# A change to a kernel

A Trainium2 kernel in raw Bass. Each change is traced through the code before it is run; then its result is given, and at the end why.

## The inputs

From the reference program:

~~~python
D_MODEL = 1024
BATCH = 1
SEQ = 256
DEPTH = 2
HEAD_DIM = 64
N_HEADS = D_MODEL // HEAD_DIM
N_HEADS_A = N_HEADS // 2
N_KV_A = N_HEADS_A // 4
N_HEADS_B = N_HEADS - N_HEADS_A
D_FF = 4 * D_MODEL
GRID_W = 64
AXIAL_THETA = 10000.0
ROPE_THETA = 500000.0
ROPE_DIM = HEAD_DIM // 4
BLOCK_Q = 128
DILATED_PATTERNS = ((128, 1), (512, 4), (2048, 16))
NORM_EPS = 1e-6
NEG_INF = -1e30
QA_W = N_HEADS_A * HEAD_DIM
KVA_W = N_KV_A * HEAD_DIM
QB_W = N_HEADS_B * HEAD_DIM
IN_W = QA_W + 2 * KVA_W + 3 * QB_W
MIX_W = QA_W + QB_W
D_A = D_MODEL // 2
HEAD_A = 64
N_HEADS_A_2 = D_A // HEAD_A
LORA_DECAY = 64
LORA_ICLR = 64
LORA_GATE = 128
N_DIR = 2
C_RWKV = 3 * D_A + N_DIR * LORA_DECAY + N_DIR * LORA_ICLR + LORA_GATE
RWKV_SPLITS = [D_A, 2 * D_A, 3 * D_A, 3 * D_A + N_DIR * LORA_DECAY,
               3 * D_A + N_DIR * LORA_DECAY + N_DIR * LORA_ICLR]
DECAY_SCALE = math.exp(-0.5)
GN_EPS = 64e-5
HEAD_B = 64
D_B = D_MODEL // 2
N_HEADS_B_2 = D_B // (2 * HEAD_B)
def setup_inputs(seed=0):
    out = dict(first_inputs(seed))
    for name, value in second_inputs(seed + 1).items():
        if name != "x":
            out[name + "_2"] = value
    return out
def setup_inputs(seed=0):
    import zlib
    import numpy as np
    out = dict(_drawn_inputs(seed))
    spreads = {}
    factors = {'q_norm': 4.014,
     'k_norm': 4.505,
     'out_norm_b': 2.768,
     'norm_ffn1_2': 4.372,
     'ln_x_g_2': 23.565,
     'ln_x_b_2': 21.74,
     'q_gain_2': 8.0,
     'k_gain_2': 8.0,
     'subln_g_2': 15.478,
     'norm_ffn2_2': 5.373}
    for name, (base, spread) in spreads.items():
        noise = np.random.default_rng([zlib.crc32(name.encode()), seed]).standard_normal(out[name].shape)
        drawn = base * np.exp(spread * noise) if base else spread * noise
        out[name] = __import__('jax').numpy.asarray(drawn.astype(out[name].dtype))
    for name, factor in factors.items():
        out[name] = (out[name] * factor).astype(out[name].dtype)
    return out
~~~

## The kernel

This version passes the check below. Parts that the changes do not touch are left out, as marked.

~~~python
from contextlib import ExitStack
import concourse.bass as bass
from concourse import mybir
F32 = mybir.dt.float32
ALU = mybir.AluOpType
ACT = mybir.ActivationFunctionType
AX = mybir.AxisListType
P = 128
S = 256
D = 1024
DT = D // P
NORM_EPS = 1e-6
BANK = 512
SLOT = 4096
class Core:
    def __init__(self, nc, ctx):
        self.nc = nc
        self.psum = ctx.enter_context(nc.psum_tensor("psum", [P, 8, BANK], F32))
        self.slots = [ctx.enter_context(nc.sbuf_tensor(f"weight_slot{s}", [P, SLOT], F32)) for s in range(2)]
        self.xT = ctx.enter_context(nc.sbuf_tensor("xT", [P, DT, S], F32))
        self.hT = ctx.enter_context(nc.sbuf_tensor("hT", [P, DT, S], F32))
        self.scratch = ctx.enter_context(nc.sbuf_tensor("scratch", [P, 2 * DT, S], F32))
        self.sq, self.root = self.scratch[:, 0:DT, :], self.scratch[:, DT:2 * DT, :]
        self.rstd = ctx.enter_context(nc.sbuf_tensor("rstd", [P, S], F32))[:, :]
        self.square_sum = ctx.enter_context(nc.sbuf_tensor("square_sum", [P, S], F32))[:, :]
        self.eps = ctx.enter_context(nc.sbuf_tensor("eps", [P, 4], F32))
        self.used = []
    def sem(self, name):
        s = self.nc.alloc_semaphore(name)
        self.used.append(s)
        return s
# ... lines 32 to 47 left out
def in_pairs(eng, n_chunks, first_slot, chunk, unrolled=0, after=0):
    pairs = n_chunks // 2
    begin, looped = after // 2, max(pairs - unrolled - after // 2, 0)
    def one(c, turn, place):
        chunk(c, turn, (first_slot + place) % 2)
    if looped > 1:
        with eng.Fori(0, looped) as i:
            one(2 * i + 2 * begin, i + begin, 0)
            one(2 * i + 2 * begin + 1, i + begin, 1)
        begin += looped
    for i in range(begin, pairs):
        one(2 * i, i, 0)
        one(2 * i + 1, i, 1)
# ... lines 61 to 67 stand in the diff
        self.landed = [core.sem(f"{name}_landed{s}") for s in range(2)]
# ... lines 69 to 77 stand in the diff
            sp.dma_start(dst, src).then_inc(self.landed[slot], 16)
    def prefetch(self, sp):
# ... lines 80 to 152 stand in the diff
    squared_dve = core.sem(f"{name}_squared_dve")
    summed = core.sem(f"{name}_summed")
    rooted = core.sem(f"{name}_rooted")
    inverted = core.sem(f"{name}_inverted")
    sq, root = core.sq, core.root
    n = len(groups)
    with nc.Block() as block:
        @block.sync
        def _(sp):
            if loads is not None:
                loads(sp)
        @block.gpsimd
        def _(pool):
            if beside is not None:
                beside.pool(pool, 4)
        @block.scalar
        def _(act):
            for g in groups:
                a, b = g[0], g[(len(g) - 1) // 2]
                act.activation(sq[:, a - groups[0][0]:b + 1 - groups[0][0], :], src[:, a:b + 1, :],
                               ACT.Square).then_inc(squared_act, 1)
            if beside is not None:
                beside.act(act, 2)
            for i in range(n):
                act.wait_ge(summed, i + 1)
                act.activation(root[:, i, :], core.psum[:, i, 0:S], ACT.Sqrt, bias=core.eps[:, 0:1],
                               scale=1.0 / width).then_inc(rooted, 1)
            if beside is not None:
                beside.act(act, 2)
        @block.tensor
        def _(pe):
# ... lines 184 to 186 left out
            for i, g in enumerate(groups):
# ... lines 188 to 195 left out
                last.then_inc(summed, 1)
# ... lines 197 to 199 left out
        def _(dve):
            for g in groups:
                if len(g) > 1:
                    a, b = g[(len(g) - 1) // 2 + 1], g[-1]
                    dve.tensor_tensor(sq[:, a - groups[0][0]:b + 1 - groups[0][0], :], src[:, a:b + 1, :],
                                      src[:, a:b + 1, :], ALU.mult).then_inc(squared_dve, 1)
            for i, g in enumerate(groups):
                dve.wait_ge(rooted, i + 1)
                dve.reciprocal(root[:, i, :], root[:, i, :]).then_inc(inverted, 1)
                dve.wait_ge(inverted, i + 1)
                for t in g:
                    dve.scalar_tensor_tensor(dst[:, t, :], src[:, t, :], gains(t), root[:, i, :],
                                             ALU.mult, ALU.mult)
def open_layer(core, name, load_params, gain, first_stream, later=(), at_hand=()):
    nc = core.nc
    landed = core.sem(f"{name}_landed")
    with nc.Block() as block:
        @block.sync
        def _(sp):
            for dst, src in load_params:
                sp.dma_start(dst, src).then_inc(landed, 16)
            first_stream.prefetch(sp)
            for dst, src, sem in later:
                sp.dma_start(dst, src).then_inc(sem, 16)
            sp.wait_ge(landed, 16 * len(load_params))
            for sem, value in at_hand:
                sp.wait_ge(sem, value)
        @block.scalar
        def _(act):
            act.activation(core.sq[:, :, :], core.xT[:], ACT.Square)
        @block.vector
        def _(dve):
            dve.wait_ge(landed, 16 * len(load_params))
            for t in range(DT):
                dve.tensor_scalar(core.hT[:, t, :], core.xT[:, t, :], gain[:, t:t + 1], None, ALU.mult)
def scaled_tiles(core, dst, n_tiles, extra=None):
    def dve_chunk(dve, c, turn, slot, banks, ready, act_done):
        for j in range(n_tiles):
            ready(j)
            last = dve.tensor_tensor(dst[:, bass.ds(c * n_tiles + j, 1), :], banks[j].unsqueeze(1),
                                     core.rstd.unsqueeze(1), ALU.mult)
        if extra is not None:
            extra(dve, c)
        return last
    return dve_chunk
def adding(core, name, n_tiles, scale, gain=None):
    if gain is None:
        def dve_chunk(dve, c, turn, slot, banks, ready, act_done):
            for j in range(n_tiles):
                ready(j)
                at = core.xT[:, bass.ds(c * n_tiles + j, 1), :]
                last = dve.scalar_tensor_tensor(at, banks[j].unsqueeze(1), scale, at, ALU.mult, ALU.add)
            return last
        return {"act_chunk": None, "dve_chunk": dve_chunk}, None
    added = core.sem(f"{name}_added")
    summed = core.sem(f"{name}_squares_summed")
    def opening(dve):
        dve.memset(core.square_sum, 0.0).then_inc(summed, 1)
    def dve_chunk(dve, c, turn, slot, banks, ready, act_done):
        for j in range(n_tiles):
            ready(j)
            at = core.xT[:, bass.ds(c * n_tiles + j, 1), :]
            dve.scalar_tensor_tensor(at, banks[j].unsqueeze(1), scale, at, ALU.mult, ALU.add).then_inc(added, 1)
        for j in range(n_tiles):
            dve.wait_ge(added, c * n_tiles + j + 1)
            last = dve.tensor_scalar(core.hT[:, bass.ds(c * n_tiles + j, 1), :],
                                     core.xT[:, bass.ds(c * n_tiles + j, 1), :],
                                     gain[:, bass.ds(c * n_tiles + j, 1)], None, ALU.mult)
        for j in range(n_tiles):
            dve.wait_ge(act_done, n_tiles * turn + j + 1)
            dve.wait_ge(summed, c * n_tiles + j + 1)
            dve.tensor_tensor(core.square_sum, core.square_sum, core.sq[:, slot * n_tiles + j, :], ALU.add)\
               .then_inc(summed, 1)
        return last
    def act_chunk(act, c, turn, slot, banks, ready, act_done):
        for j in range(n_tiles):
# ... lines 276 to 282 stand in the diff
        return core.slots[s][:, 0:k_tiles * cols].rearrange("p (k n) -> p k n", n=cols)
    def load(c, s):
        return [(slot_view(s), view[layer, :, :, bass.ts(c, cols)])]
    def tiles(s):
        return [[(slot_view(s)[:, k, j * P:(j + 1) * P], src[:, k, :]) for k in range(k_tiles)]
                for j in range(cols // P)]
    return Stream(core, name, n_chunks, load, tiles, act_chunk, dve_chunk, **options)
class Background:
    def __init__(self, core, name, first_slot, n_chunks, load, pieces):
        self.core, self.first_slot, self.load, self.pieces, self.n_chunks = core, first_slot, load, pieces, n_chunks
        self.landed = [core.sem(f"{name}_landed{s}") for s in range(2)]
        self.made, self.copied, self.scaled = (core.sem(f"{name}_{x}") for x in ("made", "copied", "scaled"))
        self.n_loads = len(load(0, 0))
        self.at = {"pe": 0, "act": 0, "pool": 0}
    def issue(self, sp, c, slot):
        for dst, src in self.load(c, slot):
            sp.dma_start(dst, src).then_inc(self.landed[slot], 16)
    def release_slot(self, sp, c):
        sp.wait_ge(self.made, max(i for i, piece in enumerate(self.pieces) if piece[0] == c - 2) + 1)
    def reload(self, sp, c):
        self.release_slot(sp, c)
        self.issue(sp, c, (self.first_slot + c) % 2)
    def pe(self, pe, n):
        for i in range(self.at["pe"], self.at["pe"] + n):
            c, products, _ = self.pieces[i]
            slot = (self.first_slot + c) % 2
            if i == 0 or self.pieces[i - 1][0] != c:
                pe.wait_ge(self.landed[slot], 16 * self.n_loads * (c // 2 + 1))
            if i >= 2:
                pe.wait_ge(self.copied, i - 1)
            products = products(slot)
# ... lines 314 to 323 left out
    def pool(self, pool, n):
        for i in range(self.at["pool"], self.at["pool"] + n):
            out = self.pieces[i][2]
            pool.wait_ge(self.copied, i + 1)
            pool.tensor_tensor(out, out, self.core.rstd, ALU.mult).then_inc(self.scaled, 1)
        self.at["pool"] += n
HD = 64
A_TILES = range(0, 5)
VA_TILE = 5
QB_TILE, KB_TILE, VB_TILE = 6, 10, 14
PROJ_TILES = 18
def window_projection(core, w_in, layer, proj, first_slot):
# ... lines 336 to 338 left out
    def load(c, s):
        first = (QB_TILE + 4 * c) * P
        return [(slot_view(s), view[layer, :, :, first:first + 4 * P])]
    def products(j):
# ... lines 343 to 345 left out
def rope_stage(core, proj, values, k_swapped, cst, beside, next_stream):
# ... lines 347 to 355 left out
    tiles = [(t, "A", t < 4) for t in A_TILES] + [(t, "B", t < KB_TILE) for t in range(QB_TILE, VB_TILE)]
# ... lines 357 to 359 left out
        def _(sp):
            for c in range(2):
                beside.release_slot(sp, 3 + c)
                next_stream.issue(sp, c, (next_stream.first_slot + c) % 2)
# ... lines 364 to 396 left out
        def _(act):
            def store(i):
                act.wait_ge(turned, i + 1)
                act.activation(values[:, :, i * P:(i + 1) * P],
                               core.psum[:, 4 + i % 2, 0:S].rearrange("p (k c) -> p k c", k=2),
                               ACT.Copy).then_inc(stored, 1)
            beside.act(act, 6)
            store(0)
            act.wait_ge(keys_swapped, 1)
            act.activation(k_swapped[:, :], core.psum[:, 5, 0:S], ACT.Copy).then_inc(keys_copied, 1)
            beside.act(act, 2)
            for i in range(1, len(v_tiles)):
                store(i)
# ... lines 410 to 425 left out
        def _(dve):
            for i, (t, kind, is_q) in enumerate(tiles):
                sin = cst[f"sin{kind}{'q' if is_q else 'k'}"]
                dve.wait_ge(swapped, i + 1)
                if i >= 2:
                    dve.wait_ge(rotated, i - 1)
                dve.tensor_tensor(core.root[:, i % 2, :], core.psum[:, i % 4, 0:S], sin, ALU.mult)\
                   .then_inc(by_sin, 1)
                dve.wait_ge(by_sin, i + 1)
                dve.wait_ge(by_cos, i + 1)
                dve.tensor_tensor(proj[:, t, :], proj[:, t, :], core.root[:, i % 2, :], ALU.add)\
                   .then_inc(rotated, 1)
def attention_stage(core, proj, values, k_swapped, yT, cst, work):
# ... lines 439 to 444 left out
    inverted = core.sem("att_inverted")
# ... lines 446 to 467 left out
    def before(h):
        return sum(is_biased(i) for i in range(h + 1))
    with nc.Block() as block:
# ... lines 471 to 529 left out
        def _(dve):
# ... lines 531 to 534 left out
            def peak(h):
# ... lines 536 to 539 left out
                if is_biased(h):
                    dve.tensor_tensor(biased_s[:, h % DEEP, :, :], scores, cst["window"], ALU.add)\
                       .then_inc(biased, 1)
                    dve.wait_ge(biased, before(h))
                    scores = biased_s[:, h % DEEP, :, :]
                dve.tensor_reduce(negmax[:, h % DEEP, :], scores, AX.X, ALU.max, negate=True).then_inc(maxed, 1)
            def normalize(h):
                dve.wait_ge(exped, 2 * (h + 1))
                dve.reciprocal(sums[:, h % DEEP, :], sums[:, h % DEEP, :]).then_inc(inverted, 1)
                dve.wait_ge(inverted, h + 1)
# ... lines 550 to 560 left out
class Pack:
    def __init__(self):
        self.at, self.width = {}, 0
# ... lines 564 to 581 left out
def first_block(core, layers, w):
    nc = core.nc
    ctx = ExitStack()
    with ctx:
        def sb(name, shape):
            return ctx.enter_context(nc.sbuf_tensor(name, shape, F32))
# ... lines 588 to 594 left out
        core.ones = cst["ones"]
        proj = sb("proj", [P, PROJ_TILES, S])
        yT = sb("yT", [P, DT, S])
        uT = sb("uT", [P, 32, S])
# ... lines 599 to 609 left out
            def _(sp):
                sp.dma_start(core.xT[:], w["x"]).then_inc(x_landed, 16)
                sp.dma_start(consts[:], w["first_consts"]).then_inc(start_loads, 16)
                sp.dma_start(final[:], w["final_norm"]).then_inc(start_loads, 16)
                sp.wait_ge(x_landed, 16)
            @block.vector
            def _(dve):
                dve.memset(core.eps[:, 0:1], NORM_EPS)
                dve.memset(core.eps[:, 1:2], GN_EPS)
        share = core.second_consts.shape[1] // layers
        assert share * layers == core.second_consts.shape[1]
        with nc.Fori(0, layers) as layer:
            def relu_scaled(dve, c, turn, slot, banks, ready, act_done):
                for j in range(4):
                    ready(j)
                    if j == 0:
                        dve.wait_ge(squared[slot], turn + 1)
                    last = dve.scalar_tensor_tensor(relu[:, slot, j, :], banks[j], 0.0, core.rstd, ALU.max, ALU.mult)
# ... lines 628 to 630 left out
            def squares(act, c, turn, slot, banks, ready, act_done):
                for j in range(4):
                    if j < 3:
                        act.wait_ge(scaled[slot], 3 * turn + j + 1)
                    else:
                        act.wait_ge(up.evacuated[slot], turn + 2)
                    last = act.activation(uT[:, bass.ds(c * 4 + j, 1), :], relu[:, slot, j, :].unsqueeze(1),
                                          ACT.Square)
                last.then_inc(squared[slot], 1)
            scaled = [core.sem(f"up_scaled{s}") for s in range(2)]
            squared = [core.sem(f"up_squared{s}") for s in range(2)]
            def up_opening(dve):
                for s in range(2):
                    dve.sem_inc(squared[s], 1)
            out_adds, out_opening = adding(core, "out", 2, 1.0, par["norm2"])
            down_adds, _ = adding(core, "down", 1, 1.0)
            project = plain_stream(core, "proj", w["w_in"][:, :, 0:QB_TILE * P], layer, DT, 2, 384, core.hT,
                                   dve_chunk=scaled_tiles(core, proj, 3))
# ... lines 649 to 655 stand in the diff
                         core.second_landed)], [(start_loads, 32)])
            project.run(then=window_project, squares=[core.sq[:, t, :] for t in range(DT)])
            norm_stage(core, "qk_norm", proj, proj,
                       lambda t: par["q_norm" if t < 4 else "k_norm"][:, 0:1],
                       [[t] for t in A_TILES], cst["head_ones"], HD, lambda sp: window_project.reload(sp, 2),
                       window_project)
            rope_stage(core, proj, values, k_swapped, cst, window_project, out)
# ... lines 663 to 671 stand in the diff
        core.close_layer()
        core.release()
F2 = 2816
F2T = F2 // P
G_DIRS = 2
R_TILE, K_TILE, V_TILE, DW_TILE, DA_TILE, DG_TILE = 0, 4, 8, 12, 13, 14
DQ_TILE, DK_TILE, DV_TILE = 15, 19, 23
PT = 27
# ... lines 680 to 684 left out
def second_params():
    p = Pack()
    for name, n in (("norm_ffn1", DT), ("norm_mix", DT), ("norm_ffn2", DT), ("mu", 15), ("w0", 8), ("a0", 8),
# ... lines 688 to 691 left out
def second_consts():
    p = Pack()
    for name, n in (("ident", P), ("ones", P), ("head_ones", P), ("alibi", 4 * 2 * S), ("keep", 2 * 2 * P),
# ... lines 695 to 697 left out
def swiglu_streams(core, name, w_gate_up, w_down, layer, uT, work, gain=None):
    view = w_gate_up.rearrange("l (k p) (b n) -> l p k b n", p=P, b=2)
    gated = core.sem(name + "_gated")
    scaled = core.sem(name + "_scaled")
    def slot_view(s):
        return core.slots[s][:].rearrange("p (k b n) -> p k b n", k=DT, b=2)
    def load(c, s):
        return [(slot_view(s)[:, :, b, :], view[layer, :, :, b, bass.ts(c, 256)]) for b in range(2)]
    def tiles(s):
        return [[(slot_view(s)[:, k, b, j * P:(j + 1) * P], core.hT[:, k, :]) for k in range(DT)]
                for j in range(2) for b in range(2)]
    def act_chunk(act, c, turn, slot, banks, ready, act_done):
        for j in range(2):
            act.wait_ge(scaled, 2 * c + j + 1)
            act.activation(work[:, slot, 2 + j, :], work[:, slot, j, :], ACT.Sigmoid).then_inc(act_done, 1)
    def dve_chunk(dve, c, turn, slot, banks, ready, act_done):
        gate, sigmoid = work[:, slot, 0:2, :], work[:, slot, 2:4, :]
        up = core.sq[:, 2 * slot:2 * slot + 2, :]
        for j in range(2):
# ... lines 717 to 733 stand in the diff
    HEADS = 4
    QK_NORM, TURN_V, LAMBDA, HEAD, OUT_NORM = 0, 11, 15, 18, 38
    BEATS = OUT_NORM + 7
    def __init__(self, core, pT, oT, cst, par, b):
        self.core, self.pT, self.oT, self.cst, self.par, self.b = core, pT, oT, cst, par, b
        self.squared = core.sem("diff_squared")
        self.summed = core.sem("diff_summed")
        self.rooted = core.sem("diff_rooted")
        self.inverted = core.sem("diff_inverted")
# ... lines 743 to 772 left out
    def pe(self, pe, k):
        core, b = self.core, self.b
        item = self.norm_item(k, 1)
        if item:
            n, _, _, matrix, _ = item
            pe.wait_ge(self.squared, n + 1)
            if n >= 2:
                pe.wait_ge(self.rooted, n - 1)
            pe.matmul(core.psum[:, 6 + n % 2, 0:S], matrix, core.square_sum, start=True, stop=True)\
              .then_inc(self.summed, 1)
        j = k - self.TURN_V
        if 0 <= j < self.HEADS:
            pe.wait_ge(self.rooted, 8)
# ... lines 786 to 823 left out
    def act(self, act, k):
        core, b = self.core, self.b
        item = self.norm_item(k, 0)
        if item:
            n, src, _, _, _ = item
            if n >= 1:
                act.wait_ge(self.summed, n)
            if n >= 8:
                act.wait_ge(self.stored, 2 * self.HEADS)
            act.activation(core.square_sum, src, ACT.Square).then_inc(self.squared, 1)
        item = self.norm_item(k, 2)
        if item:
            n, _, _, _, width = item
            act.wait_ge(self.summed, n + 1)
            if n >= 2:
                act.wait_ge(self.normed, n - 1)
            act.activation(b["root"][:, n % 2, :], core.psum[:, 6 + n % 2, 0:S], ACT.Sqrt, bias=core.eps[:, 0:1],
                           scale=1.0 / width).then_inc(self.rooted, 1)
# ... lines 842 to 851 left out
        if part == 1:
            for m in range(2):
                act.wait_ge(self.maxed, 2 * j + m + 1)
                for qt in range(2):
                    act.activation(b["probs"][:, m, qt, :], b["probs"][:, m, qt, :], ACT.Exp,
                                   bias=b["negmax"][:, m, qt:qt + 1],
# ... lines 858 to 867 left out
    def dve(self, dve, k):
        core, b, par, lam = self.core, self.b, self.par, self.b["lam"]
        item = self.norm_item(k, 3)
        if item:
            n, src, gain, _, _ = item
            root = b["root"][:, n % 2, :]
            dve.wait_ge(self.rooted, n + 1)
            dve.reciprocal(root, root).then_inc(self.inverted, 1)
            dve.wait_ge(self.inverted, n + 1)
# ... lines 877 to 900 left out
        if part == 2:
# ... lines 902 to 904 left out
            dve.reciprocal(sums[:, :, :], sums[:, :, :]).then_inc(self.sums_ready, 1)
# ... lines 906 to 916 left out
def token_mixer(core, pT, mixed, mu):
    step = core.sem("shift_steps")
    n_steps = [0]
    def mix(dve, part):
        a, b = 5 * part, 5 * part + 5
        def then(ins):
# ... lines 923 to 935 left out
def diff_projection(core, w_in, layer, pT, first_slot):
# ... lines 937 to 939 left out
    def load(c, s):
        first = (DQ_TILE + 4 * c) * P
        return [(slot_view(s), view[layer, :, :, first:first + 4 * P])]
    def products(j):
# ... lines 944 to 946 left out
def scan_inputs_stage(core, pT, b, cst, par, mix, beside):
# ... lines 948 to 963 left out
    with nc.Block() as block:
# ... lines 965 to 992 left out
        def _(sp):
            beside.reload(sp, 2)
        @block.gpsimd
        def _(pool):
            beside.pool(pool, 4)
            pool.wait_ge(scanned, 1)
            pool.tensor_tensor(b["decay"][:, :, :, :], b["sum"][:, :, :, :], b["decay"][:, :, :, :], ALU.subtract)
            beside.pool(pool, 4)
        @block.scalar
        def _(act):
# ... lines 1003 to 1005 left out
            for i, (kind, g, n) in enumerate(items):
                beside.act(act, pieces_at.get(i, 0))
                if i == 16:
                    act.wait_ge(mixed, 2)
                    for n_k in range(4):
                        key, gain = pT[:, K_TILE + n_k, :], par["k_k"][:, n_k:n_k + 1]
                        act.activation(core.sq[:, n_k, :], key, ACT.Square, scale=gain).then_inc(keyed, 1)
                        act.activation(b["kk"][:, n_k, :], key, ACT.Copy, scale=gain).then_inc(keyed, 1)
# ... lines 1014 to 1017 left out
                else:
                    dst, bias = (b["decay"], par["w0"]) if kind == "decay" else (b["rate"], par["a0"])
# ... lines 1020 to 1068 left out
def scan_operands_stage(core, pT, b, cst, beside):
# ... lines 1070 to 1086 left out
    BANKS = 6
    with nc.Block() as block:
        @block.gpsimd
        def _(pool):
            for g in range(2):
                pool.wait_ge(exped, 3 * g + 3)
                pool.tensor_tensor(b["key"][:, g], b["key"][:, g], b["sum"][:, g], ALU.mult).then_inc(keys_fed, 1)
            beside.pool(pool, 4)
# ... lines 1095 to 1150 left out
def chunk_stage(core, b, cst, bufs, diff):
# ... lines 1152 to 1187 left out
    with nc.Block() as block:
        @block.tensor
        def _(pe):
# ... lines 1191 to 1197 left out
            for rnd, (tt, j) in enumerate(rounds):
                for at, name in enumerate(steps):
                    for g in range(2):
# ... lines 1201 to 1221 left out
                        elif name == "turn":
                            for q in range(4):
                                product(b["key"], tt, j, g, q, 3 * g + q % 2)
                            pe.wait_ge(dve_took, count(by_dve, "products", rnd, g))
# ... lines 1226 to 1314 left out
        def _(dve):
            n_steps = [0]
            def then(ins):
# ... lines 1318 to 1356 left out
def state_stage(core, b, cst, par, oT, gates, next_stream):
# ... lines 1358 to 1365 left out
    rooted = core.sem("outputs_rooted")
# ... lines 1367 to 1373 left out
    with nc.Block() as block:
        @block.sync
        def _(sp):
            for c in range(2):
                gates.issue(sp, c, (gates.first_slot + c) % 2)
            for c in range(2, gates.n_chunks):
                gates.reload(sp, c)
            for c in range(2):
                gates.release_slot(sp, gates.n_chunks + c)
                next_stream.issue(sp, c, (next_stream.first_slot + c) % 2)
        @block.gpsimd
        def _(pool):
            gates.pool(pool, N_GATES)
        @block.tensor
        def _(pe):
# ... lines 1389 to 1409 left out
            for turn, (src, first, sem) in enumerate(((y, 2, mean_made), (y2, 4, var_made))):
# ... lines 1411 to 1418 left out
        def _(act):
            gates.act(act, 3)
            act.wait_ge(var_made, 1)
            act.activation(rt, bank4(4), ACT.Sqrt, bias=core.eps[:, 1:2], scale=1.0 / HD).then_inc(rooted, 1)
            gates.act(act, 4)
            for i in range(0, N_GATES, 4):
                if i < N_GATES - 8:
                    gates.act(act, 4)
                elif i < N_GATES - 4:
                    gates.act(act, 1)
                act.wait_ge(gates.scaled, i + 4)
                tiles = b["gates"][i // DT][:, i % DT:i % DT + 4, :]
                act.activation(tiles, tiles, ACT.Sigmoid)
        @block.vector
        def _(dve):
            n_steps = [0]
            def then(ins):
# ... lines 1436 to 1456 left out
            dve.wait_ge(rooted, 1)
# ... lines 1458 to 1464 left out
            dve.tensor_tensor(oT, yc, b["gate"][:, :, :], ALU.mult)
N_GATES = 2 * DT
def gate_products(core, w_in, layer, gates):
# ... lines 1468 to 1470 left out
    def load(c, s):
        first = (PT + 4 * c) * P
        return [(slot_view(s), view[layer, :, :, first:first + 4 * P])]
    def products(j):
        return lambda s: [(slot_view(s)[:, k, j * P:(j + 1) * P], core.hT[:, k, :]) for k in range(DT)]
    return Background(core, "gates", 0, N_GATES // 4, load,
                      [(i // 4, products(i % 4), gates[i // DT][:, i % DT, :]) for i in range(N_GATES)])
def merge_stream(core, layer, w, oaT, obT, gates, mergedT, tmp):
# ... lines 1479 to 1481 left out
    def load(c, s):
        return [(slot_view(s)[:, x], branch[layer, :, x, :, bass.ts(c, 2 * P)]) for x in range(2)]
    def tiles(s):
        return [[(slot_view(s)[:, x, k, j * P:(j + 1) * P], (oaT, obT)[x][:, k, :]) for k in range(4)]
                for j in range(2) for x in range(2)]
    gated = core.sem("merge_gated")
    def dve_chunk(dve, c, turn, slot, banks, ready, act_done):
        for j in range(2):
            for x in range(2):
                ready(2 * j + x)
                dve.tensor_tensor(tmp[:, slot, 2 * j + x, :].unsqueeze(1), banks[2 * j + x].unsqueeze(1),
                                  gates[x][:, bass.ds(c * 2 + j, 1), :], ALU.mult).then_inc(gated, 1)
        for j in range(2):
            dve.wait_ge(gated, 4 * c + 2 * j + 2)
# ... lines 1496 to 1502 stand in the diff
    with ctx:
        def sb(name, shape):
            return ctx.enter_context(nc.sbuf_tensor(name, shape, F32))
        cpack, ppack = second_consts(), second_params()
        consts = core.second_consts
        params = sb("second_parameters", [P, ppack.width])
        lam_work = sb("lam_work", [P, 8])
        cst = {n: cpack.of(consts, n) for n in cpack.at}
        par = {n: ppack.of(params, n) for n in ppack.at}
        core.ones = cst["ones"]
        pT = sb("pT", [P, 28, S])
        hidden = sb("hidden", [P, 24, S])
        def eight(ap):
            return ap.rearrange("p (g n) t -> p g n t", g=2)
        b = {"decay": eight(hidden[:, 0:8, :]), "sum": eight(hidden[:, 8:16, :]), "incl": eight(hidden[:, 16:24, :]),
             "rate": sb("rate", [P, 2, 4, S]), "key": sb("key", [P, 2, 4, S]), "ar": sb("ar", [P, 2, 2, 4, S]),
             "kk": sb("kk", [P, 4, S]), "bonus": sb("bonus", [P, 4, S]), "gate": sb("gate", [P, 4, S])}
# ... lines 1520 to 1557 left out
            def _(sp):
                sp.wait_ge(core.second_landed, 16 * layers)
        with nc.Fori(0, layers) as layer:
            params_landed, lams_landed = core.sem("second_params_rest_landed"), core.sem("lambda_init_landed")
# ... lines 1562 to 1565 left out
            ffn1_up, ffn1_down, ffn1_opening = swiglu_streams(
                core, "ffn1", w["ffn1_in_2"], w["ffn1_out_2"], layer, hidden, work, par["norm_mix"])
            project = plain_stream(core, "proj2", w["w_in_2"][:, :, 0:DQ_TILE * P], layer, DT, 5, 384, core.hT,
                                   dve_chunk=scaled_tiles(core, pT, 3, mix_between),
                                   first_slot=ffn1_down.next_slot, unrolled=2)
            diff_project = diff_projection(core, w["w_in_2"], layer, pT, project.next_slot)
            gates = gate_products(core, w["w_in_2"], layer, b["gates"])
            merge = merge_stream(core, layer, w, oaT, obT, b["gates"], mergedT, work)
            out_adds, out_opening = adding(core, "out2", 2, 1.0, par["norm_ffn2"])
            out = plain_stream(core, "out2", w["w_out_2"], layer, DT, 4, 256, mergedT, **out_adds)
            ffn2_up, ffn2_down, _ = swiglu_streams(
                core, "ffn2", w["ffn2_in_2"], w["ffn2_out_2"], layer, hidden, work)
            open_layer(core, "second_params",
# ... lines 1579 to 1595 stand in the diff
    import numpy as np
    a = np.asarray(a)
    return np.ascontiguousarray(a.reshape(a.shape[:-1] + (-1, P)).swapaxes(-1, -2))
def _first_constants():
    import numpy as np
    pack = first_consts()
    out = np.zeros((P, pack.width), np.float32)
    put = lambda name, a: out.__setitem__((slice(None), slice(*np.cumsum(pack.at[name]))), a)
    p = np.arange(P)
    put("ident", np.eye(P))
    put("ones", 1.0)
# ... lines 1607 to 1620 left out
    for q, scale in (("q", HD ** -0.5), ("k", 1.0)):
# ... lines 1622 to 1627 left out
    bias = np.where(count > 0, np.log(np.maximum(count, 1)), -1e30)
    put("window", bias.reshape(2, P, S).transpose(1, 0, 2).reshape(P, 2 * S))
    return out
def _second_constants():
# ... lines 1632 to 1641 left out
    bias = -slopes[:, None, None] * np.abs(t[:, None] - t[None, :]).astype(np.float32)
# ... lines 1643 to 1684 left out
def build_program(nc, w, out):
    layers = w["w_in"].shape[0]
    with ExitStack() as ctx:
        core = Core(nc, ctx)
        core.second_consts = ctx.enter_context(nc.sbuf_tensor("second_constants", [P, second_consts().width], F32))
        core.second_landed = nc.alloc_semaphore("second_constants_landed")
        first_block(core, layers, w)
        second_block(core, layers, w)
        written = nc.alloc_semaphore("output_written")
        with nc.Block() as block:
            @block.sync
            def _(sp):
                sp.dma_start(out, core.xT[:]).then_inc(written, 16)
                sp.wait_ge(written, 16)
# ... lines 1699 to 1710 left out
~~~

## The check

Each version is built for the chip and then run in the instruction-level simulator with its race detector on. The run must end, and the outputs must be finite and agree with the reference within bounds. A version can fail by a data race, a semaphore race, a deadlock, NaN or inf, wrong values, a read of memory that it has not written, or a refusal by the build. The simulator fills memory that was never written with NaN and refuses most reads of bytes that still belong to an earlier tile. The race detector takes semaphore waits and drains, with what follows from them, as order. Queue order serves between TensorE's matmuls and transposes, except in the row-tile case below; on another engine it does not order a compute instruction's write after an earlier compute instruction's read, whatever the distance. It also counts as data races, when nothing orders them, two engines on one PSUM bank and 32-partition quadrant, reads included; two matmuls from different row tiles of one tiling mode into one bank and quadrant; and two Pool instructions in which different Q7 cores both read or both write the same 16 partitions, the cores being counted from each operand's start partition. A wait on an engine's compute instruction covers its earlier compute instructions. Most reads of SBUF or PSUM bytes last written under another tensor's name are refused, padding included.

## Change 1, to the kernel above

~~~diff
--- before.py
+++ after.py
@@ -61,7 +61,8 @@
     if n_chunks % 2:
         one(n_chunks - 1, pairs, 0)
 class Stream:
-    def __init__(self, core, name, n_chunks, load, tiles, act_chunk, dve_chunk, first_slot=0, unrolled=0):
+    def __init__(self, core, name, n_chunks, load, tiles, act_chunk, dve_chunk, first_slot=0, unrolled=0,
+                 results=None, written=None):
         self.core, self.n_chunks, self.load, self.tiles = core, n_chunks, load, tiles
         self.act_chunk, self.dve_chunk = act_chunk, dve_chunk
         self.first_slot, self.unrolled = first_slot, unrolled
@@ -69,9 +70,10 @@
         self.ready = [core.sem(f"{name}_ready{s}") for s in range(2)]
         self.act_done = [core.sem(f"{name}_act_done{s}") for s in range(2)]
         self.evacuated = [core.sem(f"{name}_evacuated{s}") for s in range(2)]
-        self.name = name
         self.n_tiles = len(tiles(0))
         self.n_loads = len(load(0, 0))
+        self.name = name
+        self.results, self.written = results or self.n_tiles, written
         self.next_slot = (first_slot + n_chunks) % 2
     def issue(self, sp, c, slot):
         for dst, src in self.load(c, slot):
@@ -80,73 +82,110 @@
         for c in range(2):
             self.issue(sp, c, (self.first_slot + c) % 2)
     def banks(self, slot):
-        return [self.core.psum[:, slot * self.n_tiles + j, 0:S] for j in range(self.n_tiles)]
+        return [self.core.psum[:, slot * 4 + j, 0:S] for j in range(self.n_tiles)]
+    def uses(self, slot):
+        return (self.n_chunks + (slot == self.first_slot)) // 2
+    def wait_written(self, eng, slot):
+        eng.wait_ge(self.evacuated[slot], self.uses(slot) + 1)
+        if self.written is not None:
+            self.written(eng, slot, self.uses(slot), slot != self.next_slot)
     def run(self, then=None, squares=None, opening=None, arrived=None):
+        run_streams(self.core, [(self, dict(squares=squares, opening=opening, arrived=arrived))], then)
+    def sync_part(self, sp, then, arrived):
+        def chunk(c, turn, slot):
+            sp.wait_ge(self.ready[slot], self.n_tiles * (turn + 1))
+            self.issue(sp, c, slot)
+        in_pairs(sp, self.n_chunks, self.first_slot, chunk, self.unrolled, after=2)
+        if then is not None:
+            for c in range(2):
+                slot = (then.first_slot + c) % 2
+                sp.wait_ge(self.ready[slot], self.n_tiles * (self.uses(slot) + 1))
+                then.issue(sp, c, slot)
+        if arrived is not None:
+            sp.wait_ge(arrived, 16)
+    def tensor_part(self, pe, before, squares):
         core, n_tiles = self.core, self.n_tiles
-        landed, ready, act_done, evacuated = self.landed, self.ready, self.act_done, self.evacuated
-        second_slot = 1 - self.first_slot
+        for s in range(2):
+            pe.sem_inc(self.ready[s], n_tiles)
+        def sum_squares():
+            for k, sq in enumerate(squares):
+                last = pe.matmul(self.sum_bank, core.ones, sq, start=(k == 0), stop=(k == len(squares) - 1))
+            last.then_inc(self.summed, 1)
+        def chunk(c, turn, slot, late=None):
+            pe.wait_ge(self.landed[slot], 16 * self.n_loads * (turn + 1))
+            pe.wait_ge(self.evacuated[slot], turn + 1)
+            for j, (bank, products) in enumerate(zip(self.banks(slot), self.tiles(slot))):
+                for k, (lhsT, rhs) in enumerate(products):
+                    if late is not None and j == 0 and k == len(products) - late:
+                        before.wait_written(pe, 1 - slot)
+                        if squares is not None:
+                            sum_squares()
+                    last = pe.matmul(bank, lhsT, rhs, start=(k == 0), stop=(k == len(products) - 1))
+                last.then_inc(self.ready[slot], 1)
+        if before is None:
+            if squares is not None:
+                sum_squares()
+            in_pairs(pe, self.n_chunks, self.first_slot, chunk, self.unrolled)
+        else:
+            before.wait_written(pe, self.first_slot)
+            pe.sem_inc(self.evacuated[self.first_slot], 1)
+            chunk(0, 0, self.first_slot, late=before.results)
+            chunk(1, 0, 1 - self.first_slot)
+            in_pairs(pe, self.n_chunks, self.first_slot, chunk, self.unrolled, after=2)
+    def scalar_part(self, act, squares):
+        core = self.core
         if squares is not None:
-            summed, rooted, inverted = (core.sem(f"{self.name}_{x}") for x in ("summed", "rooted", "inverted"))
-        sum_bank = core.psum[:, 7 if second_slot else n_tiles - 1, 0:S]
-        shape = (self.n_chunks, self.first_slot)
-        def uses(slot):
-            return (self.n_chunks + (slot == self.first_slot)) // 2
-        with core.nc.Block() as block:
-            @block.sync
-            def _(sp):
-                def chunk(c, turn, slot):
-                    sp.wait_ge(ready[slot], n_tiles * (turn + 1))
-                    self.issue(sp, c, slot)
-                in_pairs(sp, *shape, chunk, self.unrolled, after=2)
-                if then is not None:
-                    for c in range(2):
-                        slot = (then.first_slot + c) % 2
-                        sp.wait_ge(ready[slot], n_tiles * (uses(slot) + 1))
-                        then.issue(sp, c, slot)
-                if arrived is not None:
-                    sp.wait_ge(arrived, 16)
-            @block.tensor
-            def _(pe):
-                for s in range(2):
-                    pe.sem_inc(ready[s], n_tiles)
-                if squares is not None:
-                    for k, sq in enumerate(squares):
-                        last = pe.matmul(sum_bank, core.ones, sq, start=(k == 0), stop=(k == len(squares) - 1))
-                    last.then_inc(summed, 1)
-                def chunk(c, turn, slot):
-                    pe.wait_ge(landed[slot], 16 * self.n_loads * (turn + 1))
-                    pe.wait_ge(evacuated[slot], turn + 1)
-                    for bank, products in zip(self.banks(slot), self.tiles(slot)):
-                        for k, (lhsT, rhs) in enumerate(products):
-                            last = pe.matmul(bank, lhsT, rhs, start=(k == 0), stop=(k == len(products) - 1))
-                        last.then_inc(ready[slot], 1)
-                in_pairs(pe, *shape, chunk, self.unrolled)
-            @block.scalar
-            def _(act):
-                if squares is not None:
-                    act.wait_ge(summed, 1)
-                    act.activation(core.rstd, sum_bank, ACT.Sqrt, bias=core.eps[:, 0:1], scale=1.0 / D)\
-                       .then_inc(rooted, 1)
-                def chunk(c, turn, slot):
-                    self.act_chunk(act, c, turn, slot, self.banks(slot),
-                                   lambda j: act.wait_ge(ready[slot], n_tiles * (turn + 1) + j + 1), act_done[slot])
-                if self.act_chunk is not None:
-                    in_pairs(act, *shape, chunk, self.unrolled)
-            @block.vector
-            def _(dve):
-                dve.sem_inc(evacuated[self.first_slot], 1)
-                if opening is not None:
-                    opening(dve)
-                if squares is not None:
-                    dve.wait_ge(rooted, 1)
-                    dve.reciprocal(core.rstd, core.rstd).then_inc(inverted, 1)
-                    dve.wait_ge(inverted, 1)
-                dve.sem_inc(evacuated[second_slot], 1)
-                def chunk(c, turn, slot):
-                    self.dve_chunk(dve, c, turn, slot, self.banks(slot),
-                                   lambda j: dve.wait_ge(ready[slot], n_tiles * (turn + 1) + j + 1),
-                                   act_done[slot]).then_inc(evacuated[slot], 1)
-                in_pairs(dve, *shape, chunk, self.unrolled)
+            act.wait_ge(self.summed, 1)
+            act.activation(core.rstd, self.sum_bank, ACT.Sqrt, bias=core.eps[:, 0:1], scale=1.0 / D)\
+               .then_inc(self.rooted, 1)
+        def chunk(c, turn, slot):
+            self.act_chunk(act, c, turn, slot, self.banks(slot),
+                           lambda j: act.wait_ge(self.ready[slot], self.n_tiles * (turn + 1) + j + 1),
+                           self.act_done[slot])
+        if self.act_chunk is not None:
+            in_pairs(act, self.n_chunks, self.first_slot, chunk, self.unrolled)
+    def vector_part(self, dve, before, squares, opening):
+        core = self.core
+        if before is None:
+            dve.sem_inc(self.evacuated[self.first_slot], 1)
+        if opening is not None:
+            opening(dve)
+        if squares is not None:
+            dve.wait_ge(self.rooted, 1)
+            dve.reciprocal(core.rstd, core.rstd).then_inc(self.inverted, 1)
+            dve.wait_ge(self.inverted, 1)
+        dve.sem_inc(self.evacuated[1 - self.first_slot], 1)
+        def chunk(c, turn, slot):
+            self.dve_chunk(dve, c, turn, slot, self.banks(slot),
+                           lambda j: dve.wait_ge(self.ready[slot], self.n_tiles * (turn + 1) + j + 1),
+                           self.act_done[slot]).then_inc(self.evacuated[slot], 1)
+        in_pairs(dve, self.n_chunks, self.first_slot, chunk, self.unrolled)
+def run_streams(core, chain, then=None):
+    streams = [stream for stream, _ in chain]
+    options = [dict(squares=None, opening=None, arrived=None) | given for _, given in chain]
+    before = [None] + streams[:-1]
+    for stream, o in zip(streams, options):
+        stream.sum_bank = core.psum[:, 4 * (1 - stream.first_slot) + 3, 0:S]
+        if o["squares"] is not None:
+            stream.summed, stream.rooted, stream.inverted = (
+                core.sem(f"{stream.name}_{x}") for x in ("summed", "rooted", "inverted"))
+    with core.nc.Block() as block:
+        @block.sync
+        def _(sp):
+            for stream, after, o in zip(streams, streams[1:] + [then], options):
+                stream.sync_part(sp, after, o["arrived"])
+        @block.tensor
+        def _(pe):
+            for stream, older, o in zip(streams, before, options):
+                stream.tensor_part(pe, older, o["squares"])
+        @block.scalar
+        def _(act):
+            for stream, o in zip(streams, options):
+                stream.scalar_part(act, o["squares"])
+        @block.vector
+        def _(dve):
+            for stream, older, o in zip(streams, before, options):
+                stream.vector_part(dve, older, o["squares"], o["opening"])
 def norm_stage(core, name, src, dst, gains, groups, summing, width, loads=None, beside=None):
     nc = core.nc
     squared_act = core.sem(f"{name}_squared_act")
@@ -276,7 +315,10 @@
             act.wait_ge(added, c * n_tiles + j + 1)
             act.activation(core.sq[:, slot * n_tiles + j, :].unsqueeze(1),
                            core.xT[:, bass.ds(c * n_tiles + j, 1), :], ACT.Square).then_inc(act_done, 1)
-    return {"act_chunk": act_chunk, "dve_chunk": dve_chunk}, opening
+    def written(eng, slot, uses, is_last):
+        if is_last:
+            eng.wait_ge(summed, DT + 1)
+    return {"act_chunk": act_chunk, "dve_chunk": dve_chunk, "written": written}, opening
 def plain_stream(core, name, weight, layer, k_tiles, n_chunks, cols, src, act_chunk=None, dve_chunk=None, **options):
     view = weight.rearrange("l (k p) n -> l p k n", p=P)
     def slot_view(s):
@@ -649,7 +691,8 @@
             window_project = window_projection(core, w["w_in"], layer, proj, project.next_slot)
             out = plain_stream(core, "out", w["w_out"], layer, DT, 4, 256, yT, first_slot=1, **out_adds)
             up = plain_stream(core, "up", w["w_mlp_in"], layer, DT, 8, 512, core.hT, squares, relu_scaled,
-                              first_slot=1)
+                              first_slot=1,
+                              written=lambda eng, slot, uses, is_last: eng.wait_ge(squared[slot], uses + 1))
             down = plain_stream(core, "down", w["w_mlp_out"], layer, 32, 8, P, uT, first_slot=1, **down_adds)
             open_layer(core, "first_params", [(params[:], w["first_params"][layer])], par["norm1"], project,
                        [(core.second_consts[:, bass.ts(layer, share)], w["second_consts"][:, bass.ts(layer, share)],
@@ -663,9 +706,9 @@
             attention_stage(core, proj, values, k_swapped, yT, cst, work)
             norm_stage(core, "out_norm", yT, yT, lambda t: par["out_norm"][:, t:t + 1],
                        [range(0, 4), range(4, 8)], cst["ones"], D // 2)
-            out.run(then=up, opening=out_opening)
-            up.run(then=down, squares=[core.square_sum], opening=up_opening)
-            down.run()
+            run_streams(core, [(out, dict(opening=out_opening)),
+                               (up, dict(squares=[core.square_sum], opening=up_opening)),
+                               (down, {})])
             core.close_layer()
         norm_stage(core, "final_norm", core.xT, core.xT, lambda t: final[:, t:t + 1], [range(DT)],
                    cst["ones"], D)
@@ -717,17 +760,17 @@
             ready(2 * j)
             dve.tensor_tensor(gate[:, j, :], banks[2 * j], core.rstd, ALU.mult).then_inc(scaled, 1)
             ready(2 * j + 1)
-            last = dve.tensor_tensor(up[:, j, :], banks[2 * j + 1], core.rstd, ALU.mult)
+            scaled_up = dve.tensor_tensor(up[:, j, :], banks[2 * j + 1], core.rstd, ALU.mult)
             if j == 0:
-                last.then_inc(gated, 1)
+                scaled_up.then_inc(gated, 1)
             dve.wait_ge(act_done, 2 * turn + j + 1)
             dve.tensor_tensor(gate[:, j, :], gate[:, j, :], sigmoid[:, j, :], ALU.mult).then_inc(gated, 1)
             dve.wait_ge(gated, 3 * c + 2 + j)
-            dve.tensor_tensor(uT[:, bass.ds(c * 2 + j, 1), :], gate[:, j, :].unsqueeze(1),
-                              up[:, j, :].unsqueeze(1), ALU.mult)
+            last = dve.tensor_tensor(uT[:, bass.ds(c * 2 + j, 1), :], gate[:, j, :].unsqueeze(1),
+                                     up[:, j, :].unsqueeze(1), ALU.mult)
         return last
     adds, opening = adding(core, name + "_down", 1, 0.5, gain)
-    up = Stream(core, name + "_up", F2 // 256, load, tiles, act_chunk, dve_chunk)
+    up = Stream(core, name + "_up", F2 // 256, load, tiles, act_chunk, dve_chunk, results=2)
     down = plain_stream(core, name + "_down", w_down, layer, F2T, 8, P, uT, first_slot=up.next_slot, **adds)
     return up, down, opening
 class DiffAttention:
@@ -1496,7 +1539,7 @@
             last = dve.tensor_tensor(mergedT[:, bass.ds(c * 2 + j, 1), :], tmp[:, slot, 2 * j, :].unsqueeze(1),
                                      tmp[:, slot, 2 * j + 1, :].unsqueeze(1), ALU.add)
         return last
-    return Stream(core, "merge", DT // 2, load, tiles, None, dve_chunk)
+    return Stream(core, "merge", DT // 2, load, tiles, None, dve_chunk, results=2)
 def second_block(core, layers, w):
     nc = core.nc
     ctx = ExitStack()
@@ -1579,17 +1622,16 @@
                        [(params[:, 0:DT], w["second_params"][layer][:, 0:DT])], par["norm_ffn1"], ffn1_up,
                        [(params[:, DT:], w["second_params"][layer][:, DT:], params_landed),
                         (lams[:], w["lam_consts"][layer], lams_landed)])
-            ffn1_up.run(then=ffn1_down, arrived=params_landed, squares=[core.sq[:, t, :] for t in range(DT)])
-            ffn1_down.run(then=project, arrived=lams_landed, opening=ffn1_opening)
-            project.run(then=diff_project, squares=[core.square_sum])
+            run_streams(core, [
+                (ffn1_up, dict(arrived=params_landed, squares=[core.sq[:, t, :] for t in range(DT)])),
+                (ffn1_down, dict(arrived=lams_landed, opening=ffn1_opening)),
+                (project, dict(squares=[core.square_sum]))], then=diff_project)
             scan_inputs_stage(core, pT, b, cst, par, mix, diff_project)
             scan_operands_stage(core, pT, b, cst, diff_project)
             chunk_stage(core, b, cst, bufs, DiffAttention(core, pT, obT, cst, par, att))
             state_stage(core, b, cst, par, oaT[:, :, :], gates, merge)
-            merge.run(then=out)
-            out.run(then=ffn2_up, opening=out_opening)
-            ffn2_up.run(then=ffn2_down, squares=[core.square_sum])
-            ffn2_down.run()
+            run_streams(core, [(merge, {}), (out, dict(opening=out_opening)),
+                               (ffn2_up, dict(squares=[core.square_sum])), (ffn2_down, {})])
             core.close_layer()
         core.release()
 def _feature_tiles(a):
~~~

### Trace

1. Hunks in order.
- `Stream.__init__` gains `results` and `written`.
- `banks` becomes `slot * 4 + j`.
- `run` is split into `sync_part`, `tensor_part`, `scalar_part` and `vector_part`. `run_streams` places several streams in one `nc.Block()`.
- The sum bank becomes `4 * (1 - first_slot) + 3`.
- `adding` returns `written`, a wait on `summed`.
- `up` gets a `written` on `squared`.
- The chain out, up, down shares a block.
- In swiglu, `last` becomes the write of `uT`, with `results=2`; merge also gets `results=2`.
- The second block chains ffn1_up, ffn1_down, project, and then merge, out, ffn2_up, ffn2_down. `arrived` stays on the first two streams of the first of these chains.

2. Banks. A 4-tile stream uses 0-3 and 4-7, as before. `out` (2 tiles) uses 0,1 and 4,5. `down` uses 0 and 4. project (3 tiles) uses 0-2 and 4-6. With `first_slot` 1 the sum bank is 3, and with 0 it is 7, always in the second slot's half. Does anything still read it? `sum_squares()` follows `before.wait_written(pe, 1 - slot)`, so the older stream's last banks have been read. Chunk 1 cannot overwrite the sum before `dve.sem_inc(self.evacuated[1 - self.first_slot], 1)`, which comes after `rooted` and `inverted`. No bank clash here.

3. First chain, out to up. `out` has chunks 0..3 in slots 1,0,1,0, so `uses` is 2 and 2 and `next_slot` is 1. `up` waits `evacuated[1] >= 3`: one initial increment plus chunks 0 and 2. hT tiles 0,1,4,5 are then written. Tiles 2,3 came from chunk 1, earlier on DVE than chunk 2, and are covered by the same wait. Products k=0..5 run, and at k = 8-2 = 6 the wait is `evacuated[0] >= 3`, covering tiles 6,7. There `slot != self.next_slot` is 0 != 1, so `summed >= 9` is waited: the memset plus 8 adds. The sum matmul therefore reads a complete `square_sum`.

4. up to down. Eight chunks give `uses` 4 per slot. `squared[1] >= 5` means the opening 1 plus chunks 0,2,4,6, so uT 0..27 are written. At k = 32-4 = 28, `squared[0] >= 5` covers chunk 7, tiles 28..31. Both counts match.

5. Loops. With `after=2` and 8 chunks, pairs=4, begin=1, looped=3: c runs 2..7 and turn 1..3. For 4 chunks looped is 1, unrolled as range(1,2). For project (5 chunks, unrolled=2) looped is 0, then chunks 2,3 and the odd chunk 4 at turn 2. For ffn1_up, 11 chunks end with turn 5 in slot 0, `uses(0)` is 6 and `evacuated[0] >= 7` is reachable.

6. Initial increments. `pe.sem_inc(self.evacuated[self.first_slot], 1)` replaces DVE's. Can a DVE increment stand in for it? DVE's first increment there follows `ready` of chunk 0, whose matmul follows PE's own wait for value 1. No other increment can meet the wait. No cycle forms either: PE's late wait depends on the older stream's DVE and ACT work, whose matmuls are already issued.

7. Swiglu. ffn1_up chunk 10 writes uT tiles 20,21; down has 22 products, so the late wait falls at k=20. Chunk 9 in slot 1 covers tiles 18,19. `last` is now the uT write, so `evacuated` covers it. The bank reads are earlier on DVE and covered too. `gated` on the first `up` write survives under the name `scaled_up`.

8. Same-engine overwrites. rstd is rewritten by ACT in project after `summed`, behind PE's waits on ffn1_down's DVE work, which lies after ffn1_up's reads. In ffn2_up, DVE writes `core.sq` after DVE reads of it in `out`; the path `summed >= 9`, sum matmul, `rooted`, DVE wait orders them. `down` writes xT after `ready`, behind the earlier readers.

9. DMA into the weight slots: the SP waits `ready[slot] >= n_tiles * (uses(slot) + 1)` before issuing the next stream's chunk, so every matmul of that slot is complete. This holds across the chain.

10. `arrived`. The block end used to follow each stream, so what SP waited for held for all engines of the next stream. Now, for ffn1_up, `sync_part` issues `then.issue(sp, c, slot)` for ffn1_down's chunks 0 and 1 and only afterwards runs `sp.wait_ge(arrived, 16)` on `params_landed`. What does ffn1_down read from that DMA? `swiglu_streams(..., par["norm_mix"])` passes the gain, and the pack lists `("norm_ffn1", DT), ("norm_mix", DT)`, so norm_mix occupies columns 8..15. `open_layer` awaits only `params[:, 0:DT]`; `params[:, DT:]` is signalled on `params_landed` through `later`, and this call passes no `at_hand`.

11. Following chunk 0 of ffn1_down on DVE: it waits `ready[1] >= 2`, then `added`, and executes `dve.tensor_scalar(core.hT[...], core.xT[...], gain[:, bass.ds(0, 1)], ...)`, reading params column 8. `ready` comes from PE, which waited for `landed[1]` of down's chunk 0 and for ffn1_up's results. That chunk's DMA was issued before SP's `params_landed` wait. Nothing from SP after that wait reaches DVE before this read. Chunk 1 (column 9) is the same. Chunk 2 and later have a path, because their DMA is issued after the wait.

12. Could an intermediate DMA close it? The parameter DMA was issued earlier on SP than ffn1_up's chunk 2, whose semaphore PE waited on. The Trainium skill's DMA page says completion is not FIFO per issuing engine and that only the full 16 means all of a DMA's data landed. So on that reading queue position closes nothing. Lines 1562 to 1565 are left out; the printed parts show no other wait on `params_landed`.

13. `lams_landed` is different: its data is used in the chunk stage, a later block, after SP's wait. The mix parameters read in project come after DVE's down chunks 2 and later, whose weights were issued after the wait, so those are ordered.

14. Weighing: counts, banks and slots agree throughout. The missing order is between the DMA write of `params[:, DT:]` and DVE's read of norm_mix columns 8 and 9 in ffn1_down chunks 0 and 1. In time the DMA would normally land long before, so values would likely be right, but a detector that takes only semaphore waits as order should report a data race in the first layer of the second block. The forecast is a data race.

Verdict before the run: it fails with a data race (chance of passing: 6 in 100).

### Result

The version passed the check.

## Why change 1 passed

A near version failed with a data race:

~~~text
RaceCondition: Single-core race (core 0)
READ(hidden) without proper synchronization with prior op WRITE(hidden) which is DVE instruction #519, but this READ is only synchronized with DVE instructions through #517.
Prior Instruction I-2963 : DVE TensorTensor out=[dt.float32@hidden_set:R[DVE_tmp_2970][[6144, 128], [1, 256]]] in=[dt.float32@ar_set+1280:[[4096, 128], [1, 256]], dt.float32@scratch_set+768:[[4096, 128], [1, 256]]] op=AluOpType.mult 
[cut]
~~~

From that version to this one:

~~~diff
--- before.py
+++ after.py
@@ -761,12 +761,12 @@
             dve.tensor_tensor(gate[:, j, :], banks[2 * j], core.rstd, ALU.mult).then_inc(scaled, 1)
             ready(2 * j + 1)
-            last = dve.tensor_tensor(up[:, j, :], banks[2 * j + 1], core.rstd, ALU.mult)
+            scaled_up = dve.tensor_tensor(up[:, j, :], banks[2 * j + 1], core.rstd, ALU.mult)
             if j == 0:
-                last.then_inc(gated, 1)
+                scaled_up.then_inc(gated, 1)
             dve.wait_ge(act_done, 2 * turn + j + 1)
             dve.tensor_tensor(gate[:, j, :], gate[:, j, :], sigmoid[:, j, :], ALU.mult).then_inc(gated, 1)
             dve.wait_ge(gated, 3 * c + 2 + j)
-            dve.tensor_tensor(uT[:, bass.ds(c * 2 + j, 1), :], gate[:, j, :].unsqueeze(1),
-                              up[:, j, :].unsqueeze(1), ALU.mult)
+            last = dve.tensor_tensor(uT[:, bass.ds(c * 2 + j, 1), :], gate[:, j, :].unsqueeze(1),
+                                     up[:, j, :].unsqueeze(1), ALU.mult)
         return last
     adds, opening = adding(core, name + "_down", 1, 0.5, gain)
~~~

Chaining removes the block end between `ffn1_up` and `ffn1_down`, so PE may read `uT` as soon as its semaphores allow. The down stream starts in slot 1 and waits for `evacuated[1] >= 6`: the initial increment plus five chunks, the last being chunk 9. That chunk writes `uT` tiles 18 and 19. Products k=0..19 run before the late wait on `evacuated[0] >= 7`, which guards chunk 10's tiles 20 and 21.

The increment hangs on `last`. Here `last` is the `uT` write, so the wait covers tile 19.

In the near version `last` was the bank read `up[:, j, :]`. After it come the gate multiply and the `uT` write, two DVE instructions later, which matches "#519" against "through #517". The operands `ar_set+1280` and `scratch_set+768` are tile 5 of `work` and tile 3 of `sq`: slot 1, j=1. The pair is likely chunk 9's write of tile 19 and PE's product k=19. The message does not say whether ffn1 or ffn2. The kernel before the change had the early `last` too, protected by the block end between the two `run` calls.

The rule comes from the check and the message: a wait on an engine's compute instruction covers it and that engine's earlier compute instructions, never later ones.

The trace in hindsight. Steps 10 and 11 read the code rightly; the forecast went wrong in step 12, and step 14 rested on it when it called the order missing for the detector. Step 12 concluded that "queue position closes nothing", from the skill page's statement that DMA completion is not FIFO per issuing engine. The same page says that each SDMA engine's increment is a strongly ordered write, which lands only after every earlier write from that engine, and step 12 left this out. Both loads are issued by SP and span 128 partitions, so both use all 16 engines, and the wait on `landed` for `ffn1_up`'s chunk 2, issued after the `params[:, DT:]` load, orders the read of columns 8 and 9. That is the likely reason for the detector's pass too, and the result does not prove it: no message names this pair.

SP's `sp.wait_ge(arrived, 16)` follows the issue of down chunks 0 and 1, and no printed wait on that load's own semaphore precedes the first gain reads. The passing version has this arrangement; its effect on a chip is not run.

Step 7 was right: it named the real protection, with the late wait at k=20 and chunk 9's tiles 18 and 19. It did not spell out that the earlier `last` would have left tile 19 uncovered for the product k=19.

To carry over. When a block end between producer and consumer is removed, check that the semaphore increment sits on the last write the consumer reads, not on an earlier bank read. Judge the ordering of DMAs separately for the check's stated rules and for the chip.
